# A change to a kernel

A Trainium2 kernel in raw Bass for eight cores. Each change is traced through the code before it is run; then its result is given, and at the end why.

## The inputs

From the reference program:

~~~python
D_MODEL = 2048
BATCH = 1
SEQ = 512
DEPTH = 1
MEM_LEN = 256
N_HEADS_A = 8
N_KV_A = 2
HEAD_DIM_A = 128
ATTN_WIDTH = N_HEADS_A * HEAD_DIM_A
KV_WIDTH = N_KV_A * HEAD_DIM_A
IDX_HEADS = 16
IDX_DIM = 64
TOPK_MAX = 256
BLOCK_Q = 128
REL_BUCKETS = 32
REL_MAX_DIST = 128
SSM_WIDTH = D_MODEL // 4
SSM_GROUP = 16
SSM_GROUPS = SSM_WIDTH // SSM_GROUP
SSM_STATE = 64
X_HEADS = 4
X_HEAD_DIM = 128
X_WIDTH = X_HEADS * X_HEAD_DIM
D_FF = (11 * D_MODEL) // 4
CONV_WIDTH = 3
EPS = 1e-6
IN_SPLITS = (ATTN_WIDTH, KV_WIDTH, KV_WIDTH, IDX_HEADS * IDX_DIM, IDX_DIM, IDX_HEADS, SSM_WIDTH, D_MODEL, D_MODEL)
IN_COLS = sum(IN_SPLITS)
kernel_name = "hybrid_dsa_s5_gated_block"
~~~

The reference program's inputs, by name, type and shape, before any split over the cores:

~~~text
x: float32 [1, 512, 2048]
mem: float32 [1, 256, 2048]
rel_bias: float32 [32, 8]
norm_mix: float32 [1, 2048]
w_in: float32 [1, 2048, 7248]
ssm_lambda_re: float32 [1, 32, 64]
ssm_lambda_im: float32 [1, 32, 64]
ssm_log_dt: float32 [1, 32]
ssm_b_re: float32 [1, 32, 64, 16]
ssm_b_im: float32 [1, 32, 64, 16]
ssm_c_re: float32 [1, 32, 16, 64]
ssm_c_im: float32 [1, 32, 16, 64]
ssm_d: float32 [1, 32, 16]
ssm_w_glu: float32 [1, 512, 512]
ssm_b_glu: float32 [1, 512]
w_branch_a: float32 [1, 1024, 2048]
w_branch_b: float32 [1, 512, 2048]
w_out: float32 [1, 2048, 2048]
norm_cross: float32 [1, 2048]
norm_mem: float32 [1, 2048]
w_cross_q: float32 [1, 2048, 512]
w_cross_kv: float32 [1, 2048, 1024]
w_cross_o: float32 [1, 512, 2048]
norm_ffn: float32 [1, 2048]
w_up: float32 [1, 2048, 11264]
ffn_conv_w: float32 [1, 3, 11264]
ffn_conv_b: float32 [1, 11264]
w_down: float32 [1, 5632, 2048]
norm_final: float32 [2048]
~~~

## The kernel

This version passes the check below. Parts that the changes do not touch are left out, as marked.

~~~python
from contextlib import ExitStack
import numpy as np
import concourse.bass as bass
from concourse import mybir
F32 = mybir.dt.float32
F32R = mybir.dt.float32r
ALU = mybir.AluOpType
ACT = mybir.ActivationFunctionType
AX_X = mybir.AxisListType.X
CORES = 8
P = 128
D = 2048
T = 512
KD = D // P
M = 256
MT = M // P
HEADS, KVH, DH = 8, 2, 128
# ... lines 18 to 32 left out
OWN = T // CORES
HALO = 2
WIN = OWN + HALO
FIRST = T - WIN
G = 4
S = 32
SETS = 3
# ... lines 40 to 44 left out
KEYS = ID + IH + KVH * P
KEYS_AT = (0, ID + IH, ID + IH + P)
QT = T // P
PRE = QT - 1
# ... lines 49 to 73 left out
for _ in range(KD // 2):
    STREAM += [("keys", 2 * KEYS), ("q", WIDE), ("q", WIDE)]
for _ in range(KD // 2):
    STREAM += [("values", 2 * KVH * P), ("ga", WIDE), ("ga", WIDE)]
STREAM += ([("gb", WIDE)] * KD + [("m", SPLIT)] * KD
           + [("wa", WIDE)] * HEADS + [("glu", WIDE)] + [("wb", WIDE)] * SB + [("wo", WIDE)] * KD
           + [("cq", WIDE)] * 4 + [("co", WIDE)] * XH + [("up", WIDE)] * (UP_PASSES * KD + KD // 2) + [("down", WIDE)] * FB)
UNITS, SIZES, OFFSETS = {}, [], []
_at = 0
for _u, (_name, _n) in enumerate(STREAM):
    UNITS.setdefault(_name, []).append(_u)
# ... lines 85 to 87 left out
AT = {n: us[0] for n, us in UNITS.items()}
END = {n: us[-1] + 1 for n, us in UNITS.items()}
# ... lines 90 to 96 left out
def open_slots(u):
    name = STREAM[u][0]
    if u < AT["m"]:
        return range(RING + 1 if u >= END["values"] + RING else RING)
    if name == "m":
        return range(MEM_RING)
    x_slot = [X_SLOT] if u < AT["up"] + KD else []
# ... lines 104 to 114 left out
_early = list(range(AT["m"], AT["m"] + MEM_RING)) + list(range(END["m"], END["m"] + AHEAD))
LOADS = list(range(RING, AT["m"])) + sorted(_early, key=lambda u: BEFORE[u])
LOADS += [u for u in range(RING, len(STREAM)) if u not in LOADS]
SPLITS = [u for u, (n, _) in enumerate(STREAM) if n in ("s", "keys", "values", "m")]
POOL_LOWS = UNITS["m"][1::2]
DVE_LOWS = [u for u in SPLITS if u not in POOL_LOWS]
def layer(nc, wstream, xt, memt, params, xrows, gfinal, b_re, b_im, c_re, c_im, rel, onehot, strips, out):
    ctx = ExitStack()
    with ctx:
# ... lines 124 to 129 left out
        ring, ring_parts = sb_parts("ring", [RING, WIDE])
# ... lines 131 to 133 left out
        window = sb("window", [KD, WIN])
        norm = sb("norm", [T + QT])
# ... lines 136 to 144 left out
        queries = sb("queries", [SETS * HEADS * S + IH * WIN])
        keys_area = sb("keys_area", [KVH * T + QT * KVH * P])
        kt, vt = carve(keys_area, [KVH, T], [QT, KVH * P])
# ... lines 148 to 150 left out
        acc = sb("acc", [SETS, T])
# ... lines 152 to 154 left out
        wi_t, widx = sb("wi_t", [WIN]), sb("widx", [SETS, G])
        rel_sb = sb("rel_sb", [HEADS])[0:BUCKETS, :]
        small = sb("small", [128])
        s5p = sb("s5p", [24, ST])
        shapes = ([[ST * 2 * GC]] * 2 + [[2, ST, 2 * GC]] + [[2, SB, P]] * 6 + [[2, SB, PRE * 2 * GC]] + [[4, ST, LO]]
                  + [[2, SB, PRE, 2 * GC]] + [[4, ST, HI]] + [[2, SB, WIN]])
# ... lines 161 to 164 left out
        y_in = sb("y_in", [SB, WIN])
        y = sb("y", [SB, WIN])
        gel = sb("gel", [SB, WIN])
        x_hi = x_area_parts[:, :].rearrange("p (k t) -> p k t", k=KD)
        xg, x_lo = (a[:, :].rearrange("p (k t) -> p k t", k=KD) for a in (late, late_parts))
        rows, rows_x, biasm = carve(late, [SETS, T], [SETS, T], [KVH * SETS, T])
        sig_b, sig_a = (a.rearrange("p s c -> p (s c)")[:, 0:KD * WIN].rearrange("p (k t) -> p k t", k=KD) for a in (rows, rows_x))
        qt, qi = carve(queries, [SETS, HEADS, S], [IH, WIN])
# ... lines 173 to 182 left out
        kct = x_area[:, MEM_SLOTS * WIDE:MEM_SLOTS * WIDE + XH * M].rearrange("p (h m) -> p h m", h=XH)
        vct = x_area[:, MEM_SLOTS * WIDE + XH * M:MEM_SLOTS * WIDE + XH * M + MT * XH * P].rearrange("p (t c) -> p t c", t=MT)
        b_raw = keys_area[:, 0:2 * T].rearrange("p (n c) -> p n c", n=2)
        b_t = keys_area[:, 2 * T:3 * T]
        values = rows[:, 0:KVH, :].rearrange("p j t -> p (j t)")
# ... lines 188 to 194 stand in the diff
        mem_norm = sb("mem_norm", [M + MT])
        mem_sum, mem_sq = mem_norm[:, 0:M], relu
        mem_chain = acc[:, 0:2, 0:M + MT]
        work, mask, above = acc[0:SETS * S, 0, :], acc[0:SETS * S, 1, :], s_rows[0:SETS * S, 0, :]
        equal = s_rows[0:SETS * S, 1, :]
        prob_t = qi[:, :, :].rearrange("p h t -> p (h t)")[:, 0:2 * T].rearrange("p (b c) -> p b c", b=2)
        act_z = acc[:, :, :].rearrange("p s (k t) -> p s k t", k=KD)
        act_x = rows_x.rearrange("p s (k t) -> p s k t", k=KD)
        cq_rows, cq_t = relu[:, 0, 0:SETS * P], relu[:, 1, 0:SETS * P]
        xprob = acc[:, :, 0:M]
        xprob_t = window[:, :, :].rearrange("p k t -> p (k t)")[:, 0:SETS * MT * P].rearrange("p (s m) -> p s m", s=SETS)
        hidden, newest = carve(x_area[:, MEM_SLOTS * WIDE:], [FB, OWN], [2 * T])
        taps = [relu[:, :, :].rearrange("p a c -> p (a c)"), window[:, :, :].rearrange("p k t -> p (k t)"), newest]
        gate = kit
        padded, = carve(rest, [16, WIN])
# ... lines 210 to 219 left out
        def sem(name):
            if name not in sems:
                sems[name] = ctx.enter_context(nc.semaphore(name))
            return sems[name]
# ... lines 224 to 230 left out
        rcol = [norm[:, T + j:T + j + 1] for j in range(QT)]
        def features_of(banks, j):
            n = len(PARTS[j])
            return banks[j][:, 0:n * WIN].rearrange("p (b t) -> p b t", t=WIN)
        def query_moves(heads, src):
            own = src[:, :, HALO:WIN].rearrange("p h (s t) -> p h s t", t=S)
# ... lines 237 to 242 left out
        def filled(eng, name):
            n = fills[name]
            eng.wait_ge(sem(f"side_done{n % 2}"), n // 2 + 1)
            return bank[6 + n % 2]
        def read(ins, name):
            return ins.then_inc(sem(f"side_read{fills[name] % 2}"), 1)
# ... lines 249 to 264 left out
        def _(pe):
# ... lines 266 to 310 left out
            def feature_unit(name, k, rhs, banks, ready=lambda j: None):
                units = len(UNITS[name])
                w = need(UNITS[name][k])
                for j, blocks in enumerate(PARTS):
                    if k == 0:
                        ready(j)
                    for b in blocks:
                        at = (b - blocks.start) * WIN
                        for h in range(2):
                            c = b * P + h * HALF_P
                            ins = mm(banks[j][h * HALF_P:(h + 1) * HALF_P, at:at + WIN], w[:, c:c + HALF_P], rhs(k),
# ... lines 322 to 325 left out
            def window_at(k):
                return window[:, k, :]
            def turn_wi():
# ... lines 329 to 335 left out
            def s5_turn(q):
                def job():
                    pe.wait_ge(sem("powers_ready"), q + 1)
                    for n in range(2):
                        turn(f"powers{q}{n}", pw[:, n, :, :].rearrange("p j t -> p (j t)"), SB)
                return job
            def s5_past(q):
                def job():
                    pe.wait_ge(sem("s_kept"), QT)
                    for n in range(2):
                        copied(pe, f"powers{q}{n}")
                        b = fill(f"past{q}{n}")
                        for j in range(SB):
                            at = j * P + q * 2 * GC
                            ins = mm(b[:, j * PRE * 2 * GC:(j + 1) * PRE * 2 * GC], pw_t[:, n, j, :],
                                     s_rows[:, :, at:at + 2 * GC], True, True)
                        ended(ins, f"past{q}{n}")
                return job
            def s5_drive(q):
                def job():
                    copied(pe, "s_in")
                    r = slice(2 * GC * q, 2 * GC * (q + 1))
                    for n in range(2):
                        copied(pe, ("b_re", "b_im")[n])
                        b = fill(f"drive{q}{n}")
                        for j in range(SB):
                            ins = mm(b[:, j * P:(j + 1) * P], bbt[r, n, j, :], s_in[r, j, :], True, True)
                        ended(ins, f"drive{q}{n}")
                return job
            def s5_out(q):
                def job():
                    pe.wait_ge(sem("states_ready"), q + 1)
                    b = fill(f"y{q}")
                    r = slice(2 * GC * q, 2 * GC * (q + 1))
                    for j in range(SB):
                        for n in range(2):
                            ins = mm(b[r, j * WIN:(j + 1) * WIN], cc[:, n, j * SB + q, :], xs[:, n, j, :], n == 0, n == 1)
                    ended(ins, f"y{q}")
                return job
# ... lines 375 to 384 left out
            def add_heads():
                pe.wait_ge(sem("weighed"), SETS * G)
                b = fill("scores")
                for s in range(SETS):
                    ins = mm(b[S * s:S * (s + 1), :], same_token[:, 0:S], acc[:, s, :], True, True)
                ended(ins, "scores")
            def spread_mask(s):
                def job():
                    pe.wait_ge(sem("mask_done"), 1)
                    b = fill(f"mask{s}")
                    r = slice(S * s, S * (s + 1))
                    ended(mm(b[:, :], same_token[r, :], mask[r, :], True, True), f"mask{s}")
                return job
            TILES = [(kv, s) for s in range(SETS) for kv in range(KVH)]
            def logits(n):
                def job():
                    kv, s = TILES[n]
                    b = fill(f"logits{n}")
                    ended(mm(b[:, :], qt[:, s, kv * G:(kv + 1) * G, :].rearrange("p h t -> p (h t)"), kt[:, kv, :], True, True), f"logits{n}")
                return job
            def turn_prob(n):
                def job():
                    kv, s = TILES[n]
                    pe.wait_ge(sem("exp_done"), n + 1)
                    turn(f"prob{n}", biasm[:, kv * SETS + s, :], QT)
                return job
            def weigh(n):
                def job():
                    kv, s = TILES[n]
                    copied(pe, f"prob{n}")
                    b = fill(f"attn{n}")
                    for j in range(QT):
                        ins = mm(b[:, 0:P], prob_t[:, n % 2, j * P:(j + 1) * P], vt[:, j, kv * P:(kv + 1) * P],
                                 j == 0, j == QT - 1)
                    ended(ins, f"attn{n}")
                return job
            def mem_norms():
# ... lines 422 to 427 left out
            def keys_unit(u):
                w = need_parts(UNITS["keys"][u])
# ... lines 430 to 437 left out
            def values_unit(u):
                w = need_parts(UNITS["values"][u])
                for j in range(KVH):
# ... lines 441 to 443 left out
                    for i in range(2):
                        k, c = 2 * u + i, (i * KVH + j) * P
# ... lines 446 to 448 left out
            def sums_of_squares():
# ... lines 450 to 453 left out
                for j in range(QT):
                    ins = mm(b[:, j:j + 1], sumsq[:, j * P:(j + 1) * P], ones[:, 0:1], True, True)
                ended(ins, "norm_down")
            def bias_rows():
                pe.wait_ge(sem("s5_in"), 16 * 6)
                b = fill("bias_near")
                ended(mm(b[0:HEADS, :], rel_sb, onehot_sb[:, 0:T], True, True), "bias_near")
                b = fill("bias_far")
                ended(mm(b[0:HEADS, 0:P], rel_sb, onehot_sb[:, T:SPAN], True, True), "bias_far")
            pe.wait_ge(sem("ones_set"), 1)
            for u in range(KD // 2):
                w = need_parts(AT["s"] + u)
                for i in range(2):
                    k = 2 * u + i
                    pe.wait_ge(sem("x_lo_done"), k + 1)
                    for j in range(QT):
# ... lines 470 to 476 left out
            def turn_s():
                pe.wait_ge(sem("s_kept"), 1)
                turn("s_in", s_last, SB)
            def turn_b():
# ... lines 481 to 483 left out
            def turn_values():
                for j in range(KVH):
                    pe.wait_ge(sem("values_kept"), j + 1)
                    turn(f"values{j}", values[:, j * T:(j + 1) * T], QT)
            idx = [dots(s, r) for s in range(SETS) for r in range(G)]
# ... lines 489 to 495 stand in the diff
                feature_unit("q", k, window_at, q_bank, q_ready)
                for job in q_jobs.get(k, ()):
                    job()
            def ga_ready(j):
                if j == 0:
# ... lines 501 to 509 stand in the diff
                feature_unit("ga", k, window_at, ga_bank, ga_ready)
                for job in ga_jobs.get(k, ()):
                    job()
            def gb_ready(j):
                if j == 0:
# ... lines 515 to 529 stand in the diff
                part_ = [mem_parts[:, k // QUARTER % 3, n, k % QUARTER, :] for n in range(2)]
                for h in range(XH):
                    if k == 0 and h % 2 == 0:
                        pe.wait_ge(sem("gate_a_done"), h // 2 + 1)
                    three(memory_keys(h), [a[:, h * P:(h + 1) * P] for a in w], part_, k == 0 and h % 2 == 0,
                          k == KD - 1 and h % 2 == 1)
                for job in jobs.get(2 * k, ()):
# ... lines 537 to 543 left out
                for job in jobs.get(2 * k + 1, ()):
                    job()
            def wa_ready(j):
                pe.wait_ge(sem("gate_b_done"), len(PARTS))
                pe.wait_ge(sem("heads_turned"), KVH * SETS)
                if j == 2:
                    pe.wait_ge(sem("mem_keys"), 2)
            for k in range(HEADS):
                feature_unit("wa", k, lambda i: ya[:, i, :], wa_bank, wa_ready)
            pe.wait_ge(sem("gelu_done"), 1)
            pe.wait_ge(sem("mem_keys"), XH)
            w = need(AT["glu"])
            for blk in range(SB):
                for k in range(SB):
                    at = k * SSM + blk * P
                    ins = mm(glu_bank[:, blk * WIN:(blk + 1) * WIN], w[:, at:at + P], gel[:, k, :], k == 0, k == SB - 1)
# ... lines 560 to 577 left out
            run("wo", AT["wo"], KD, 1, T, lambda s, k: sig_b[:, k, START[s]:START[s] + S], right)
# ... lines 579 to 582 left out
            run("cq", AT["cq"], 4, 4, P, lambda s, k: act_x[:, s, k, :], left, ready=turned_rows("cross", res, "res_ready", 0),
# ... lines 584 to 610 left out
            run("co", AT["co"], XH, 1, T, lambda s, k: oc_t[:, s * P + k * S:s * P + (k + 1) * S], right)
            for p in range(UP_PASSES + 1):
# ... lines 613 to 621 left out
                run("up", AT["up"] + p * KD, KD if whole_pass else KD // 2, 1 if whole_pass else 2, T if whole_pass else T // 2,
# ... lines 623 to 629 left out
            run("down", AT["down"], FB, 1, T, lambda s, k: hidden[:, k, s * S:(s + 1) * S], left, sets=range(2),
# ... lines 631 to 633 left out
        def _(sp):
# ... lines 635 to 644 left out
            for u in LOADS:
                if BEFORE[u] is not None:
                    sp.wait_ge(sem("units_done"), BEFORE[u] + 1)
                elif SLOT[u] == X_SLOT:
                    used(sp, "values")
                elif SLOT[u] == FIRST_S5:
                    sp.wait_ge(sem("gelu_done"), 1)
                elif SLOT[u] == FIRST_LATE:
                    sp.wait_ge(sem("heads_turned"), KVH * SETS)
# ... lines 654 to 656 left out
                at = u - END["values"] - RING
                if 0 <= at < KVH * SETS:
                    if at == 0:
                        used(sp, "values")
                        sp.wait_ge(sem("strip_out"), 16)
# ... lines 662 to 666 left out
                if u == AT["m"] + QUARTER + MEM_RING - 1:
# ... lines 668 to 673 left out
        def _(dve):
# ... lines 675 to 702 left out
            def split_low(u):
                n = SIZES[u]
                dve.wait_ge(sem("w_hi"), SPLITS.index(u) + 1)
                nc.vector.tensor_tensor(low(u, n), slots[SLOT[u]][:, 0:n], high(u, n).bitcast(F32), ALU.subtract).then_inc(
                    sem("w_lo"), 1)
# ... lines 708 to 744 left out
            for k in range(KD):
# ... lines 746 to 748 left out
                if k % 2 == 0:
                    split_low(AT["s"] + k // 2)
# ... lines 751 to 757 left out
            b = filled(dve, "bias_near")
            read(nc.vector.tensor_copy(bias_row[:, 0:T], b[0:HEADS, :]), "bias_near")
            b = filled(dve, "bias_far")
            read(nc.vector.tensor_copy(bias_row[:, T:SPAN], b[0:HEADS, 0:P]), "bias_far")
            for u in range(2):
                split_low(UNITS["keys"][u])
            v, t = (a[:, 0:T + QT] for a in chain)
            b = filled(dve, "norm_along")
            read(nc.vector.tensor_scalar(v[:, 0:T], b[:, :], 1.0 / D, EPS, ALU.mult, ALU.add), "norm_along")
            b = filled(dve, "norm_down")
            read(nc.vector.tensor_scalar(v[:, T:], b[:, 0:QT], 1.0 / D, EPS, ALU.mult, ALU.add), "norm_down")
            copied(dve, "norm_along")
            copied(dve, "norm_down")
# ... lines 771 to 777 stand in the diff
                return a.rearrange("p (j c) -> p j c", c=2 * GC)
            br, bi, bt = by_tile(b_raw[:, 0, :]), by_tile(b_raw[:, 1, :]), by_tile(b_t)
            for dst, x_, y_, op in ((bb_re, br, bi, minus), (bb_im, bi, br, plus)):
                d = by_tile(dst[:, :])
                step(mult(d, x_, cr))
# ... lines 783 to 788 left out
            b = filled(dve, "s_in")
            read(nc.vector.tensor_copy(s_in[:, :, :], b[:, :].rearrange("p (j t) -> p j t", j=SB)), "s_in")
# ... lines 791 to 799 left out
            def turns(q):
                shape = [P, SB, HI, LO]
                def coarse(r):
                    return hi[:, 2 * r + 1, q::SB, :].unsqueeze(3).to_broadcast(shape)
                def fine(r):
                    return lo[:, 2 * r + 1, q::SB, :].unsqueeze(2).to_broadcast(shape)
                c, s, t1, t2 = (a.rearrange("p j (h l) -> p j h l", l=LO) for a in (cos, sin, s1, s2))
                dve.wait_ge(sem("tables_ready"), 1)
                go(mult(c, coarse(0), fine(0)))
                go(mult(t1, coarse(1), fine(1)))
                go(mult(s, coarse(1), fine(0)))
                go(mult(t2, coarse(0), fine(1)))
                gone()
                go(minus(c, c, t1))
                go(plus(s, s, t2))
                gone()
            def states(q, between=lambda: None):
                for n in range(2):
                    copied(dve, f"drive{q}{n}")
                go(mult(s1, sin, im))
                go(mult(s2, sin, re))
                gone()
                go(mult(re, cos, re))
                go(mult(im, cos, im))
                gone()
                go(plus(re, re, s1))
                go(minus(im, im, s2))
                gone()
                between()
                dve.wait_ge(sem("past_done"), q + 1)
                for j in range(SB):
                    mag = s5p[:, 18, SB * j + q:SB * j + q + 1].to_broadcast([P, P])
                    for n, (z, w) in enumerate(((s1, re), (s2, im))):
                        go(nc.vector.tensor_tensor_scan(z[:, j, :], mag, w[:, j, :], state[:, q % 2, n, j:j + 1], ALU.mult, ALU.add))
                gone()
                w = slice(P - WIN, P)
                c, s, zr, zi = cos[:, :, w], sin[:, :, w], s1[:, :, w], s2[:, :, w]
                xr, xi, t1, t2 = xs[:, 0, :, :], xs[:, 1, :, :], re[:, :, 0:WIN], im[:, :, 0:WIN]
                go(mult(xr, c, zr))
                go(mult(t1, s, zi))
                go(mult(xi, s, zr))
                go(mult(t2, c, zi))
                gone()
                go(minus(xr, xr, t1))
                nc.vector.scalar_tensor_tensor(out=xi, in0=xi, scalar=-1.0, in1=t2, op0=ALU.mult, op1=ALU.subtract).then_inc(
                    sem("states_ready"), 1)
                gone()
            def keep_y(q):
                b = filled(dve, f"y{q}")
# ... lines 849 to 860 stand in the diff
                w = slice(ID, ID + IH)
                mult(wi_t[w, :], keys_bank[0][w, FIRST:T], norm[w, FIRST:T]).then_inc(sem("wi_kept"), 1)
                mult(kit[0:ID, :], keys_bank[0][0:ID, :], norm[0:ID, 0:T]).then_inc(sem("keys_kept"), 1)
# ... lines 864 to 870 stand in the diff
                nc.vector.tensor_copy(dst, src).then_inc(sem("q_kept1"), 1)
            for h in range(2):
                r = slice(h * ID, (h + 1) * ID)
                nc.vector.tensor_copy(qi[r, h:HEADS:2, :], f[r, HEADS - PER_BANK:, :]).then_inc(sem("q_kept1"), 1)
            split_low(UNITS["values"][1])
            b = filled(dve, "wi_rows")
# ... lines 877 to 883 stand in the diff
                if i == 0:
                    nc.vector.reduce_sum(mem_sum, sq, AX_X).then_inc(sem("mem_sq_read"), 1)
                else:
                    step(nc.vector.reduce_sum(score[:, M:2 * M], sq, AX_X))
                    plus(mem_sum, mem_sum, score[:, M:2 * M]).then_inc(sem("mem_sq_read"), 1)
                dve.wait_ge(sem("mem_sq_read"), i + 1)
            def mem_low(i):
# ... lines 891 to 896 left out
            for s in range(SETS):
                for r in range(G):
                    n = s * G + r
                    copied(dve, f"dots{s}{r}")
                    if r == 0:
                        ins = nc.vector.tensor_scalar(acc[:, s, :], relu[:, n % 2, :], widx[:, s, r:r + 1], None, ALU.mult)
                    else:
                        ins = nc.vector.scalar_tensor_tensor(out=acc[:, s, :], in0=relu[:, n % 2, :], scalar=widx[:, s, r:r + 1],
# ... lines 905 to 912 stand in the diff
                used(dve, "values")
                for j in range(KVH):
                    mult(values[:, j * T:(j + 1) * T], values_bank[j][:, :], norm[:, 0:T]).then_inc(sem("values_kept"), 1)
            b = filled(dve, "scores")
            read(plus(score[Q, :], b[Q, :], causal), "scores")
            copied(dve, "scores")
            best = small[Q, 0:8]
            for i in range(TOPK // 8):
                src = score[Q, :] if i == 0 else work
# ... lines 922 to 938 stand in the diff
            step(nc.vector.tensor_scalar(above, score[Q, :], last, None, ALU.is_gt, ALU.add, accum_out=room))
            step(nc.vector.tensor_scalar(room, room, -1.0, float(TOPK), ALU.mult, ALU.add))
            step(nc.vector.tensor_scalar(equal, score[Q, :], last, None, ALU.is_equal))
            step(nc.vector.tensor_tensor_scan(mask, ones[Q, 0:1].to_broadcast([SETS * S, T]), equal, 0.0, ALU.mult, ALU.add))
            step(nc.vector.scalar_tensor_tensor(out=mask, in0=mask, scalar=room, in1=equal, op0=ALU.is_le, op1=ALU.mult))
# ... lines 944 to 946 left out
            for s in range(SETS):
                b = filled(dve, f"mask{s}")
                for kv in range(KVH):
# ... lines 950 to 952 left out
                    if kv:
                        read(ins, f"mask{s}")
                    else:
                        step(ins)
            TILES = [(kv, s) for s in range(SETS) for kv in range(KVH)]
            def shift(n):
                kv, s = TILES[n]
                tile = biasm[:, kv * SETS + s, :]
                b = filled(dve, f"logits{n}")
                copied(dve, f"mask{s}")
                read(nc.vector.tensor_tensor_reduce(out=tile, in0=b[:, :], in1=tile, scale=1.0, scalar=LOWEST, op0=ALU.add,
                                                    op1=ALU.max, accum_out=small[:, 16 + n:17 + n]), f"logits{n}")
                copied(dve, f"logits{n}")
                nc.vector.tensor_scalar(small[:, 24 + n:25 + n], small[:, 16 + n:17 + n], -1.0, None, ALU.mult).then_inc(
                    sem("shifted"), 1)
            def normalise(n):
                dve.wait_ge(sem("exp_done"), n + 1)
                step(nc.vector.reciprocal(small[:, 40 + n:41 + n], small[:, 32 + n:33 + n]))
                kv, s = TILES[n]
                b = filled(dve, f"attn{n}")
                read(nc.vector.tensor_scalar(head_out[:, n % 2, :], b[:, 0:P], small[:, 40 + n:41 + n], None, ALU.mult), f"attn{n}")
                copied(dve, f"attn{n}")
                blocks(ya[:, kv * G:(kv + 1) * G, START[s]:START[s] + S],
                       head_out[:, n % 2, :].rearrange("p (b t) -> p b t", t=S)).then_inc(sem("heads_turned"), 1)
                dve.wait_ge(sem("heads_turned"), n + 1)
            def mem_norms():
                b = filled(dve, "mem_norm")
                v, t = mem_chain[:, 0, :], mem_chain[:, 1, :]
                read(nc.vector.tensor_scalar(v, b[:, 0:M + MT], 1.0 / D, EPS, ALU.mult, ALU.add), "mem_norm")
                copied(dve, "mem_norm")
                inverse_root(mem_norm[:, :], v, t, "mem_norm_ready", 1)
            def gelu(part):
                t = spin[:, 0, :, 0:WIN]
# ... lines 986 to 994 left out
            def state_turn(q):
                turns(q)
                states(q)
            def memory(i):
                mem_squares(i)
# ... lines 1000 to 1015 stand in the diff
                for job, i in jobs.get(n, ()):
                    job(i)
            mem_norms()
            used(dve, "m")
# ... lines 1020 to 1034 left out
            def features(name, s, dst, gain):
                b = filled(dve, f"{name}{s}")[:, :].rearrange("p (i g t) -> p i g t", i=4, g=G)
                by = whole(gain).rearrange("p (g i) -> p i g", g=G).unsqueeze(3).to_broadcast([P, 4, G, S])
                read(mult(dst[:, s, :, :].rearrange("p (g i) t -> p i g t", g=G), b, by), f"{name}{s}")
# ... lines 1039 to 1048 left out
            def row_norm(name, dst, count):
                v, t = small[:, 80:83], small[:, 84:87]
                b = filled(dve, name)
                read(nc.vector.tensor_scalar(v, b[:, 0:SETS], 1.0 / D, EPS, ALU.mult, ALU.add), name)
# ... lines 1053 to 1062 left out
            for n in range(2):
                b = filled(dve, f"cross_logits{n}")
# ... lines 1065 to 1069 left out
            b = filled(dve, "cross_prob1")
            read(nc.vector.tensor_copy(xprob_t[:, 1, :], b[:, 0:MT * P]), "cross_prob1")
# ... lines 1072 to 1074 left out
            b = filled(dve, "cross_out")
            for s in range(SETS):
                ins = nc.vector.tensor_scalar(oc_rows[:, s * P:(s + 1) * P], b[:, s * P:(s + 1) * P], small[:, 60 + s:61 + s], None,
                                              ALU.mult)
                if s == SETS - 1:
                    read(ins, "cross_out")
# ... lines 1081 to 1125 left out
        def _(act):
# ... lines 1127 to 1131 left out
            def copy(out_, in_, scale=1.0):
                return nc.scalar.activation(out_, in_, ACT.Copy, scale=scale)
            def split_high(u):
                n = SIZES[u]
                act.wait_ge(sem(f"raw{SLOT[u]}"), 16 * USE[u])
                copy(high(u, n), slots[SLOT[u]][:, 0:n]).then_inc(sem("w_hi"), 1)
# ... lines 1138 to 1150 left out
            for k in range(KD):
# ... lines 1152 to 1155 left out
                if k % 2 == 0:
                    split_high(AT["s"] + k // 2)
                act.wait_ge(sem("xg_ready"), k + 1)
                copy(x_hi[:, k, :], xg[:, k, :]).then_inc(sem("x_hi_done"), 1)
                copy(window[:, k, :], xg[:, k, FIRST:T]).then_inc(sem("window_kept"), 1)
# ... lines 1161 to 1163 left out
            for u in range(2):
                split_high(UNITS["keys"][u])
            root(norm[:, :])
            def s5_tables(q):
                for n in range(2):
                    b = filled(act, f"powers{q}{n}")
                    read(copy(pw_t[:, n, :, :], b[:, :].rearrange("p (j t) -> p j t", j=SB)), f"powers{q}{n}")
            def s5_past(q):
                for n in range(2):
                    b = filled(act, f"past{q}{n}")
                    if q:
                        act.wait_ge(sem("ends_done"), q)
                    read(copy(vsum[:, n, :, :, :].rearrange("p j m c -> p (j m c)"), b[:, 0:SB * PRE * 2 * GC]), f"past{q}{n}")
            def s5_drive(q):
                for n in range(2):
                    b = filled(act, f"drive{q}{n}")
                    if q:
                        act.wait_ge(sem("states_ready"), q)
                    read(copy(bu[:, n, :, :], b[:, :].rearrange("p (j t) -> p j t", j=SB)), f"drive{q}{n}")
            copied(act, "bias_near")
            copied(act, "bias_far")
            act.dma_start(strips[:, :, 0:SPAN], bias_row.unsqueeze(1).to_broadcast([HEADS, S, SPAN])).then_inc(
                sem("strip_out"), 16)
            used(act, "s")
            act.wait_ge(sem("norm_done"), 1)
            for j in reversed(range(QT)):
                copy(s_last if j == PRE else s_rows[:, j, :], s_bank[j][:, :], rcol[j]).then_inc(sem("s_kept"), 1)
            def turn_b(_):
# ... lines 1192 to 1203 stand in the diff
            act.wait_ge(sem("keys_kept"), 1)
            act.dma_start(kit[ID:P, :], kit[0:ID, :]).then_inc(sem("index_keys"), 16)
            set_used(act, "q", 0)
            for dst, src in query_moves(slice(0, PER_BANK), features_of(q_bank, 0)):
                copy(dst, src).then_inc(sem("q_kept0"), 1)
            set_used(act, "q", 2)
            f = features_of(q_bank, 2)
            for h in range(2):
                r = slice(h * ID, (h + 1) * ID)
                copy(qi[r, HEADS + h:IH:2, :], f[r, :, :]).then_inc(sem("q_kept2"), 1)
            def score_dots(n):
                b = filled(act, f"dots{n // G}{n % G}")
# ... lines 1216 to 1225 stand in the diff
                for job, i in ga_turns.get(k, ()):
                    job(i)
            used(act, "values")
            for i in range(3):
                act.dma_start(mem_raw[:, i, 1, :, :], memt[:, QUARTER * i:QUARTER * (i + 1), :]).then_inc(sem(f"mem_in{i}"), 16)
# ... lines 1231 to 1239 stand in the diff
                    act.wait_ge(sem("mem_sq_read"), i)
                else:
                    act.wait_ge(sem("weighed"), SETS * G)
                nc.scalar.activation(mem_sq[:, :, :].rearrange("p a b -> p (a b)"),
                                     mem_raw[:, i % 3, 1, :, :].rearrange("p k m -> p (k m)"), ACT.Square).then_inc(
                    sem("mem_sq_done"), 1)
            def mem_high(i):
                for k in range(QUARTER):
                    ins = copy(mem_parts[:, i % 3, 0, k, :], mem_raw[:, i % 3, 1, k, :], col("g_mem", QUARTER * i + k))
# ... lines 1249 to 1256 stand in the diff
                tile = biasm[:, kv * SETS + s, :]
                act.wait_ge(sem("shifted"), n + 1)
                nc.scalar.activation(tile, tile, ACT.Exp, bias=small[:, 24 + n:25 + n],
                                     accum_out=small[:, 32 + n:33 + n]).then_inc(sem("exp_done"), 1)
            def keep_prob(n):
                b = filled(act, f"prob{n}")
                if n >= 2:
                    filled(act, f"attn{n - 2}")
                read(copy(prob_t[:, n % 2, :], b[:, :]), f"prob{n}")
            def gelu(_):
                act.wait_ge(sem("gelu_in"), 1)
                t = spin[:, 0, :, 0:WIN]
                nc.scalar.activation(gel[:, :, :], t, ACT.Sigmoid, scale=GELU_C).then_inc(sem("gelu_mid"), 1)
# ... lines 1270 to 1291 stand in the diff
                for job, i in turns.get(n, ()):
                    job(i)
            root(mem_norm[:, :])
            used(act, "m")
            act.wait_ge(sem("mem_norm_ready"), 1)
            for t in range(MT):
                copy(vct[:, t, :], mv_bank[t][:, :], mem_norm[:, M + t:M + t + 1]).then_inc(sem("mem_values"), 1)
            used(act, "glu")
            for j in range(SB):
                nc.scalar.activation(y_in[:, j, :], glu_bank[:, j * WIN:(j + 1) * WIN], ACT.Sigmoid,
# ... lines 1302 to 1312 left out
            for s in (0, 2):
                set_used(act, "cq", s)
                copy(cq_rows[:, s * P:(s + 1) * P], left[s][:, 0:P], small[:, 88 + s:89 + s]).then_inc(sem("cq_rows"), 1)
            for s in range(SETS):
                b = filled(act, f"cross_logits{s // 2}")
# ... lines 1318 to 1320 left out
                if s:
                    read(ins, f"cross_logits{s // 2}")
                else:
                    ins.then_inc(sem("cross_exp"), 1)
            for s in (0, 2):
                b = filled(act, f"cross_prob{s}")
                read(copy(xprob_t[:, s, :], b[:, 0:MT * P]), f"cross_prob{s}")
# ... lines 1328 to 1330 left out
            for p in range(UP_PASSES + 1):
# ... lines 1332 to 1335 left out
                for s in (0, 2):
                    if s == 0:
                        act.wait_ge(sem("up_set"), 2 * p + 1)
                    else:
                        act.wait_ge(sem("units_done"), AT["up"] + (KD * (p + 1) if p < UP_PASSES else KD * p + KD // 2))
                    if p:
                        act.wait_ge(sem("up_turned"), SETS * p)
                    copy(rows[:, s, 0:w], banks[s][:, 0:w], small[:, 92 + s:93 + s]).then_inc(sem(f"up_rows{s}"), 1)
# ... lines 1344 to 1351 left out
        def _(pool):
# ... lines 1353 to 1459 left out
            tt(y_in[:, :, :], s_in[:, :, P - WIN:P], whole("d_skip").unsqueeze(2).to_broadcast([P, SB, WIN]), ALU.mult).then_inc(
# ... lines 1461 to 1510 left out
def weight_stream(w_in, w_glu, w_a, w_b, w_out, w_q, w_kv, w_o, w_up, w_down):
    cuts = np.cumsum([HEADS * DH, KVH * DH, KVH * DH, IH * ID, ID, IH, SSM, D, D])
# ... lines 1513 to 1517 left out
    arrays = {"s": tiles(s, 2), "keys": tiles(np.concatenate([ki, wi, k], axis=1), 2), "values": tiles(v, 2),
              "q": tiles(np.concatenate([q, qi], axis=1), 1), "ga": tiles(ga, 1), "gb": tiles(gb, 1), "m": tiles(w_kv, 1),
              "wa": tiles(w_a[rows_of_heads(HEADS)], 1), "glu": tiles(w_glu, 4), "wb": tiles(w_b, 1), "wo": tiles(w_out, 1),
# ... lines 1521 to 1524 left out
    return np.concatenate([np.ascontiguousarray(units[name][UNITS[name].index(u)]).reshape(-1)
# ... lines 1526 to 1538 left out
def kernel(**inputs):
# ... lines 1540 to 1591 left out
    strips = nc.dram_tensor("strips", (HEADS, S, PITCH), F32, kind="Internal").ap()
# ... lines 1593 to 1596 left out
~~~

## The check

Each version is built for the chip and then run in the instruction-level simulator with its race detector on. The run must end, and the outputs must be finite and agree with the reference within bounds. A version can fail by a data race, a semaphore race, a deadlock, NaN or inf, wrong values, a read of memory that it has not written, or a refusal by the build. The simulator fills memory that was never written with NaN and refuses most reads of bytes that still belong to an earlier tile. The race detector takes semaphore waits and drains, with what follows from them, as order. Queue order serves between TensorE's matmuls and transposes, except in the row-tile case below; on another engine it does not order a compute instruction's write after an earlier compute instruction's read, whatever the distance. It also counts as data races, when nothing orders them, two engines on one PSUM bank and 32-partition quadrant, reads included; two matmuls from different row tiles of one tiling mode into one bank and quadrant; and two Pool instructions in which different Q7 cores both read or both write the same 16 partitions, the cores being counted from each operand's start partition. A wait on an engine's compute instruction covers its earlier compute instructions. Most reads of SBUF or PSUM bytes last written under another tensor's name are refused, padding included.

## Change 1, to the kernel above

~~~diff
--- before.py
+++ after.py
@@ -188,7 +188,7 @@
         chain = [bu[:, :, :, :].rearrange("p n j t -> p (n j t)"), vsum[:, :, :, :, :].rearrange("p n j m c -> p (n j m c)")]
         s_last = score[:, :]
         res = s_rows
-        ya = window[:, 0:HEADS, :]
+        ya = acc[:, :, :].rearrange("p s c -> p (s c)")[:, SETS * T - HEADS * WIN:].rearrange("p (h t) -> p h t", t=WIN)
         sumsq, sqs = acc[:, 0, :], acc[:, 1:3, :]
         onehot_sb = relu[0:BUCKETS, :, :].rearrange("p a c -> p (a c)")[:, 0:SPAN]
         bias_row = pw_t[0:HEADS, :, :, :].rearrange("p n j t -> p (n j t)")[:, 0:SPAN]
@@ -489,7 +489,8 @@
             def q_ready(j):
                 pe.wait_ge(sem("window_ready"), 1)
                 pe.wait_ge(sem("s_kept"), j + 2)
-            q_jobs = {0: [turn_s, turn_b], 6: [s5_turn(0)], 7: [s5_past(0)], 8: [s5_drive(0)], 9: [s5_turn(1)], 13: [s5_past(1)]}
+            q_jobs = {0: [turn_s], 1: [turn_b], 3: [s5_turn(0)], 4: [s5_past(0)], 5: [s5_drive(0)], 6: [s5_turn(1)], 10: [s5_past(1)],
+                      13: [s5_turn(2)], 14: [s5_out(0)]}
             for k in range(KD):
                 if k % 2 == 0:
                     keys_unit(k // 2)
@@ -501,9 +502,8 @@
                     pe.wait_ge(sem("keys_kept"), 1 + KVH)
                 else:
                     pe.wait_ge(sem(f"q_kept{j - 1}"), QUERY_MOVES[j - 1])
-            ga_jobs = {0: [turn_wi, s5_out(0), s5_turn(2)], 1: [s5_drive(1)] + idx[0:2], 2: idx[2:5], 3: idx[5:8], 4: idx[8:11],
-                       5: idx[11:12] + [add_heads], 6: [s5_past(2)], 9: [s5_out(1), s5_turn(3)], 10: [s5_drive(2)],
-                       13: [s5_past(3)]}
+            ga_jobs = {0: [turn_wi, s5_past(2)], 1: idx[0:3], 2: idx[3:6], 3: idx[6:9], 4: idx[9:12], 5: [add_heads],
+                       6: [s5_drive(1)], 7: [s5_turn(3)], 12: [s5_past(3)]}
             for k in range(KD):
                 if k % 2 == 0:
                     values_unit(k // 2)
@@ -515,15 +515,15 @@
                     pe.wait_ge(sem("q_kept2"), QUERY_MOVES[2])
                 else:
                     pe.wait_ge(sem("values_kept"), j)
-            gb_jobs = {0: [turn_values], 7: [spread_mask(0), spread_mask(1)], 8: [spread_mask(2)], 10: [logits(0), logits(1)],
-                       13: [turn_prob(0), logits(2)], 14: [turn_prob(1)]}
+            gb_jobs = {1: [spread_mask(0), spread_mask(1)], 2: [spread_mask(2)], 3: [turn_values], 4: [logits(0), logits(1)],
+                       6: [turn_prob(0), logits(2)], 8: [turn_prob(1), weigh(0)], 9: [logits(3)], 10: [turn_prob(2), weigh(1)],
+                       11: [s5_out(1)], 12: [s5_drive(2)], 13: [logits(4)], 14: [turn_prob(3)], 15: [weigh(2)]}
             for k in range(KD):
                 feature_unit("gb", k, window_at, gb_bank, gb_ready)
                 for job in gb_jobs.get(k, ()):
                     job()
-            jobs = {0: [weigh(0)], 1: [logits(3)], 3: [turn_prob(2), weigh(1)], 5: [logits(4)], 6: [turn_prob(3)], 7: [weigh(2)],
-                    8: [s5_out(2)], 9: [logits(5)], 10: [turn_prob(4), s5_drive(3)], 11: [weigh(3)], 13: [turn_prob(5)],
-                    15: [weigh(4)], 18: [weigh(5)], 22: [s5_out(3)], 26: [mem_norms]}
+            jobs = {0: [logits(5)], 1: [turn_prob(4)], 2: [weigh(3)], 4: [turn_prob(5)], 6: [weigh(4)], 8: [weigh(5)],
+                    9: [s5_out(2)], 10: [s5_drive(3)], 20: [s5_out(3)], 28: [mem_norms]}
             for k in range(KD):
                 w = need_parts(AT["m"] + k)
                 pe.wait_ge(sem("mem_lo_done"), k // QUARTER + 1)
@@ -771,7 +771,6 @@
             inverse_root(norm[:, :], v, t, "norm_done", 1)
             mult(window[:, :, :], window[:, :, :], norm[:, FIRST:T].unsqueeze(1).to_broadcast([P, KD, WIN])).then_inc(
                 sem("window_ready"), 1)
-            split_low(UNITS["keys"][2])
             wide = [P, ST, 2 * GC]
             cr, ci = (sp_(j).unsqueeze(2).to_broadcast(wide) for j in (11, 12))
             def by_tile(a):
@@ -849,12 +848,13 @@
                 r = slice(2 * GC * q, 2 * GC * (q + 1))
                 dve.wait_ge(sem("skip_ready"), 1)
                 read(plus(y[r, :, :], b[r, 0:SB * WIN].rearrange("p (j t) -> p j t", j=SB), y_in[r, :, :]), f"y{q}")
-            for u in range(3, 5):
+            for u in range(2, 4):
                 split_low(UNITS["keys"][u])
             step(nc.vector.memset(qi[:, :, :], 0.0))
             turns(0)
-            for u in range(5, KD // 2):
+            for u in range(4, KD // 2):
                 split_low(UNITS["keys"][u])
+            states(0)
             split_low(UNITS["values"][0])
             def keep_keys():
                 used(dve, "keys")
@@ -864,7 +864,8 @@
                 for j in range(KVH):
                     nc.vector.scalar_tensor_tensor(out=kt[:, j, :], in0=keys_bank[1 + j][:, :], scalar=QS, in1=norm[:, 0:T],
                                                    op0=ALU.mult, op1=ALU.mult).then_inc(sem("keys_kept"), 1)
-            states(0, keep_keys)
+            keep_keys()
+            keep_y(0)
             set_used(dve, "q", 1)
             f = features_of(q_bank, 1)
             for dst, src in query_moves(slice(PER_BANK, HEADS), f[:, 0:HEADS - PER_BANK, :]):
@@ -877,7 +878,6 @@
             read(nc.vector.tensor_scalar(widx[:, :, :], b[:, 0:SETS * G].rearrange("p (s r) -> p s r", s=SETS), WSCALE, None,
                                          ALU.mult), "wi_rows")
             copied(dve, "wi_rows")
-            keep_y(0)
             def mem_squares(i):
                 dve.wait_ge(sem("mem_sq_done"), i + 1)
                 sq = mem_sq[:, :, :].rearrange("p a b -> p (a b)").rearrange("p (k m) -> p m k", k=QUARTER)
@@ -905,8 +905,8 @@
                                                              in1=acc[:, s, :], op0=ALU.mult, op1=ALU.add)
                     ins.then_inc(sem("weighed"), 1)
                     dve.wait_ge(sem("weighed"), n + 1)
-                    if n in (3, 9):
-                        split_low(UNITS["values"][2 + n // 6])
+                    if n in (3, 8, 11):
+                        split_low(UNITS["values"][2 + n // 4])
             Q = slice(0, SETS * S)
             causal = whole("causal", Q)
             def keep_values():
@@ -922,17 +922,9 @@
                 step(nc.vector.max(best, src))
                 if i < TOPK // 8 - 1:
                     step(nc.vector.match_replace(work, best, src, LOWEST))
-                if i == 0:
-                    split_low(UNITS["values"][4])
-                if i == 2:
-                    turns(1)
-                    states(1, lambda: split_low(UNITS["values"][5]))
-                    split_low(UNITS["values"][6])
-                if i == 4:
-                    keep_y(1)
-                if i == 5:
-                    split_low(UNITS["values"][7])
-                if i == 9:
+                if i in (2, 5, 8):
+                    split_low(UNITS["values"][5 + i // 3])
+                if i == 14:
                     keep_values()
             last, room = small[Q, 7:8], small[Q, 8:9]
             copied(dve, "past31")
@@ -1000,16 +992,22 @@
                 mem_low(i)
             memory(0)
             shift(0)
+            shift(1)
+            state_turn(1)
+            shift(2)
+            normalise(0)
+            memory(1)
+            shift(3)
+            normalise(1)
+            keep_y(1)
+            shift(4)
+            memory(2)
             split_low(AT["m"])
-            shift(1)
-            memory(1)
-            shift(2)
-            memory(2)
+            normalise(2)
             split_low(AT["m"] + 2)
-            jobs = {0: [(normalise, 0)], 1: [(shift, 3)], 3: [(normalise, 1)], 4: [(state_turn, 2)], 5: [(shift, 4)],
-                    7: [(normalise, 2)], 8: [(keep_y, 2)], 9: [(shift, 5)], 11: [(normalise, 3)], 13: [(mem_squares, 3)],
-                    15: [(mem_low, 3), (normalise, 4)], 16: [(state_turn, 3)], 18: [(normalise, 5)],
-                    22: [(keep_y, 3)], 23: [(gelu, 0)], 24: [(gelu, 1)]}
+            jobs = {0: [(shift, 5)], 2: [(normalise, 3)], 4: [(state_turn, 2)], 6: [(normalise, 4)], 8: [(normalise, 5)],
+                    9: [(keep_y, 2)], 12: [(mem_squares, 3)], 13: [(mem_low, 3)], 14: [(state_turn, 3)], 20: [(keep_y, 3)],
+                    21: [(gelu, 0)], 22: [(gelu, 1)]}
             for n in range(2 * KD):
                 if n % 4 == 0 and 2 < n // 2 + 2 < KD:
                     split_low(AT["m"] + n // 2 + 2)
@@ -1192,12 +1190,14 @@
                 for n, name in enumerate(("b_re", "b_im")):
                     b = filled(act, name)
                     read(copy(bbt[:, n, :, :], b[:, :].rearrange("p (j s) -> p j s", j=SB)), name)
-            act.wait_ge(sem("strip_out"), 16)
             highs = UNITS["keys"] + UNITS["values"]
-            q_turns = {0: (turn_b, 0), 6: (s5_tables, 0), 7: (s5_past, 0), 8: (s5_drive, 0), 9: (s5_tables, 1), 13: (s5_past, 1)}
+            q_turns = {1: (turn_b, 0), 3: (s5_tables, 0), 4: (s5_past, 0), 5: (s5_drive, 0), 6: (s5_tables, 1), 10: (s5_past, 1),
+                       13: (s5_tables, 2)}
             for k in range(KD):
                 if k % 2 == 0:
                     split_high(highs[k // 2 + 2])
+                if k == 3:
+                    act.wait_ge(sem("strip_out"), 16)
                 if k in q_turns:
                     job, i = q_turns[k]
                     job(i)
@@ -1216,10 +1216,9 @@
                 if n >= 2:
                     act.wait_ge(sem("weighed"), n - 1)
                 read(nc.scalar.activation(relu[:, n % 2, :], b[:, :], ACT.Relu), f"dots{n // G}{n % G}")
-            ga_turns = {0: [(s5_tables, 2)], 1: [(s5_drive, 1), (score_dots, 0), (score_dots, 1)],
-                        2: [(score_dots, n) for n in range(2, 5)], 3: [(score_dots, n) for n in range(5, 8)],
-                        4: [(score_dots, n) for n in range(8, 11)], 5: [(score_dots, 11)], 6: [(s5_past, 2)],
-                        9: [(s5_tables, 3)], 10: [(s5_drive, 2)], 13: [(s5_past, 3)]}
+            ga_turns = {0: [(s5_past, 2)], 1: [(score_dots, n) for n in range(3)], 2: [(score_dots, n) for n in range(3, 6)],
+                        3: [(score_dots, n) for n in range(6, 9)], 4: [(score_dots, n) for n in range(9, 12)],
+                        6: [(s5_drive, 1)], 7: [(s5_tables, 3)], 12: [(s5_past, 3)]}
             for k in range(KD):
                 if k % 2 == 0 and k // 2 + 2 < KD // 2:
                     split_high(UNITS["values"][k // 2 + 2])
@@ -1231,9 +1230,6 @@
             for j in range(len(PARTS)):
                 set_used(act, "ga", j)
                 nc.scalar.activation(part(sig_a, j), features_of(ga_bank, j), ACT.Sigmoid).then_inc(sem("gate_a_done"), 1)
-            for j in range(KVH):
-                b = filled(act, f"values{j}")
-                read(copy(vt[:, :, j * P:(j + 1) * P], b[:, :].rearrange("p (i c) -> p i c", i=QT)), f"values{j}")
             def mem_square(i):
                 act.wait_ge(sem(f"mem_in{i}"), 16)
                 if i:
@@ -1249,8 +1245,9 @@
                 ins.then_inc(sem("mem_hi_done"), 1)
             mem_square(0)
             mem_high(0)
-            for u in range(3):
-                split_high(AT["m"] + u)
+            for j in range(KVH):
+                b = filled(act, f"values{j}")
+                read(copy(vt[:, :, j * P:(j + 1) * P], b[:, :].rearrange("p (i c) -> p i c", i=QT)), f"values{j}")
             TILES = [(kv, s) for s in range(SETS) for kv in range(KVH)]
             def exp(n):
                 kv, s = TILES[n]
@@ -1270,22 +1267,29 @@
             act.wait_ge(sem("mask_done"), 1)
             act.dma_start(res[:, :, :], xrows).then_inc(sem("res_in"), 16)
             exp(0)
+            exp(1)
+            keep_prob(0)
             mem_square(1)
             mem_high(1)
-            exp(1)
-            keep_prob(0)
             exp(2)
+            keep_prob(1)
+            exp(3)
+            keep_prob(2)
             mem_square(2)
             mem_high(2)
-            keep_prob(1)
+            split_high(AT["m"])
+            s5_drive(2)
+            exp(4)
+            keep_prob(3)
+            for u in range(1, 3):
+                split_high(AT["m"] + u)
             for j in range(len(PARTS)):
                 set_used(act, "gb", j)
                 nc.scalar.activation(part(sig_b, j), features_of(gb_bank, j), ACT.Sigmoid).then_inc(sem("gate_b_done"), 1)
             act.wait_ge(sem("gate_b_done"), len(PARTS))
             act.dma_start(gfin, gfinal).then_inc(sem("gfin_in"), 16)
-            turns = {2: [(exp, 3), (keep_prob, 2)], 5: [(exp, 4)], 6: [(keep_prob, 3)], 9: [(exp, 5)],
-                     10: [(keep_prob, 4), (s5_drive, 3)], 12: [(mem_square, 3)], 13: [(keep_prob, 5), (mem_high, 3)],
-                     24: [(gelu, 0)]}
+            turns = {0: [(exp, 5)], 1: [(keep_prob, 4)], 4: [(keep_prob, 5)], 10: [(s5_drive, 3)], 11: [(mem_square, 3)],
+                     12: [(mem_high, 3)], 21: [(gelu, 0)]}
             for n in range(2 * KD):
                 if n % 2 == 0 and n // 2 + 3 < KD:
                     split_high(AT["m"] + n // 2 + 3)
~~~

### Trace

1. The hunks in diff order.
 - `ya` moves from `window` to the last 528 columns of `acc`.
 - `q_jobs`, `ga_jobs`, `gb_jobs` and the m-phase `jobs` on PE are reordered, so the fill order of banks 6/7 changes (`side_done`, `side_read`).
 - On DVE the low of keys 2 moves later. `states(0)` runs before `keep_keys()`, and `keep_y(0)` runs earlier.
 - The lows of the values units move: `n in (3, 8, 11)` with `2 + n // 4`, then `i in (2, 5, 8)` with `5 + i // 3`. `keep_values` moves to i == 14.
 - `state_turn(1)` and `keep_y(1)` come after the mask, and the `normalise` calls come earlier.
 - On ACT the `strip_out` wait moves to k == 3, the turns are re-timed, and the vt copies, `s5_drive(2)` and the m highs move.

2. `ya`. The flat start is 1536 - 8*66 = 1008, so it covers columns 496..511 of `acc` row 1 and all of row 2. `mask` is `acc[0:96, 1, :]`, flat 512..1023, so columns 1008..1023 are shared. Could `normalise(0)` overwrite a mask that PE still reads? `normalise(0)` needs `exp_done` and `attn0`. DVE has by then passed `filled(dve, "mask2")`, which follows the last `spread_mask` on PE. `mem_chain` covers 0..257 and 512..769, which does not meet 1008 and up. `xprob` does overlap, but its users follow the wa stage. No clash appears in the printed lines.

3. The moved `strip_out` wait. `bias_row` is a view of `pw_t`, which the strips DMA reads. The first ACT writer of `pw_t` is `s5_tables(0)`, now at k == 3, and `if k == 3: act.wait_ge(sem("strip_out"), 16)` stands above the job call. `turn_b` at k = 1 writes `bbt`. This order is kept.

4. `pw_t` reuse. PE order is turn 0 (q3), past 0 (q4), turn 1 (q6), past 1 (q10), turn 2 (q13), past 2 (ga0), turn 3 (ga7), past 3 (ga12). Each turn follows the previous past. The Trainium skill's TensorE page states that matmuls start and complete in program order, so `side_done` of a turn covers the earlier past reads.

5. Fill parity and deadlock around q13 to ga1. The fills are powers20, powers21, y0, wi_rows, past20, past21.
 - y0 waits for ACT's read of powers20 (k = 13). wi_rows waits for powers21.
 - past20 needs `keep_y(0)`, which DVE runs after `keep_keys()`. That call waits for keys, finished at unit 29, before `s5_out(0)` at q14.
 - past21 needs DVE's wi_rows read, which follows `split_low(UNITS["values"][1])`, whose high ACT makes at k = 14.
 - `s5_out(0)` needs `states(0)`, which needs the high of keys 7 from ACT k = 10.
 No cycle appears. The pool's order is left out.

6. `xs` reuse. `states(q)` overwrites what `s5_out(q-1)` reads. DVE order is `keep_y(0)`, `state_turn(1)`, `keep_y(1)`, `state_turn(2)` (n = 4), `keep_y(2)` (n = 9), `state_turn(3)` (n = 14). Each rewrite follows the read of y, so PE has finished. `s5_drive(2)` on ACT waits for `states_ready` 2, given by `state_turn(1)`, which of ACT's work needs only what ACT has issued before.

7. The lows of the values units, run by hand. Values 0 and 1 are split before `wi_rows`. In the weigh loop:
 - n = 3: 2 + 3 // 4 = 2, so values 2.
 - n = 8: 2 + 8 // 4 = 4, so values 4.
 - n = 11: 2 + 11 // 4 = 4, so values 4 again.
 In the top-k loop, i = 2, 5, 8 give 5, 6, 7. The sequence is 0, 1, 2, 4, 4, 5, 6, 7. Is values 3 split anywhere else? No other printed `split_low` names it, and the m splits use `AT["m"]`. In the old code n = 3 and 9 gave 2 and 3, then 4 to 7 followed, so each unit was split once.

8. Does a wait stop it? Each `split_low` adds 1 to `w_lo`, so eight increments still arrive. At n = 8 DVE waits for `w_hi` of values 4. ACT makes that at ga k = 4, before `score_dots` 9, and the dots already done suffice, so nothing hangs there. The body of `need_parts` is left out. If it counts `w_lo`, as the single counter suggests, values_unit(3) at ga6 is let through by the first split of values 4, and values_unit(4) by the second. A counter cannot tell which unit was split.

9. What PE reads for values 3. `low(u, n)` is left out. An s unit has n = 2 * 512 = 1024 columns, a q unit has 2048, and a slot is `[RING, WIDE]`. Three separate parts of 1024 do not fit in 2048, so if parts live in the slot, low most likely lies over the raw columns.
 - Values 3 would then use raw as its low: high + raw, about twice the weight.
 - Values 4 would have low replaced by low - high, so high + low' is close to zero.
 - Two of eight units of the v contraction, 512 of 2048 input rows, would be doubled or dropped. That is finite and far beyond rounding.
 - Were low a separate place, values 3 would take a stale residual, a smaller error.

10. Could the failure be a refused read instead? The DMA fills `slots`, while low is apparently under `ring_parts`. If those are two tensor names, PE's read for values 3, or DVE's second read of raw for values 4, would be refused. If `ring_parts` is a retyped view of `ring`, the read is allowed. `sb_parts` is left out. Other shared areas here are carved out of a single tensor, and `.bitcast(F32)` is used on high, which favours the view.

11. A race from the doubled split? The two writes of low for values 4 are separated by DVE's own waits on `weighed`. PE's read of that unit waits for the second increment. For values 3 the DMA write reaches PE through ACT's raw wait, `w_hi`, DVE and `w_lo`. All are ordered.

12. The remaining hunks. `keep_values` at i == 14 still precedes `gb_ready`'s needs, since DVE waits only for the values units there. `turn_values` at gb3 waits for `values_kept`. ACT copies vt before `exp(0)`, and the first `weigh` comes at gb8. Nothing further is found.

13. Weighing. The certain fault on every schedule is that values 3 has no low split and values 4 has two. It goes through without a hang or a race. The forecast is a finite but wrong v, and so wrong attention output. A refusal over the tensor name is the second possibility.

Verdict before the run: it gives wrong values (chance of passing: 4 in 100).

### Result

The version read memory that it had not written, or went out of bounds.

~~~text
RuntimeError: Attempt to read data for sbuf tensor ring (id: 6) accessed memory that's potentially conflicting with
  - ring_parts (line 125, 
~~~

## Trying a fix

Step 7 found the slip and step 10 this refusal: the message, cut after `line 125, `, names `ring` (id: 6) against `ring_parts`, likely DVE's second raw read for values 4. Divisor 5 instead of 4 gives units 2, 3, 4; the other printed unit formulas are right.

~~~diff
--- before.py
+++ after.py
@@ -907,5 +907,5 @@
                     dve.wait_ge(sem("weighed"), n + 1)
                     if n in (3, 8, 11):
-                        split_low(UNITS["values"][2 + n // 4])
+                        split_low(UNITS["values"][2 + n // 5])
             Q = slice(0, SETS * S)
             causal = whole("causal", Q)
~~~

At n = 3, 8, 11 the units become 2, 3, 4, and the top-k loop adds 5, 6, 7, so every values unit is split once and the count of `w_lo` is unchanged. ACT makes the high of values 3 at ga k = 2 and of values 4 at k = 4, before dots 9, so no wait closes a cycle. The left-out pool order and the new place of `ya` may hide a second fault. Chance of passing: 72 in 100.

The patched version passed the check.

By the formula, values 3 and 4 are now split once each. The passing run shows that this, the moved `ya`, the new job order and the left-out pool order together pass the check; no hunk was tested alone, and the patched version was not run on a chip. The patch cures the fault and gives up no part of the change. `n in (3, 7, 11)` with `2 + n // 4` would also give 2, 3, 4.

## Why change 1 failed

The check refuses most reads of bytes last written under another tensor's name. Each `split_low` call reads the raw weights through `slots` and writes the low part beside or over them; `low` is left out, but the refusal together with the repair places it over the raw columns. A single split per unit is therefore safe, and a repeat is not.

Before the change the weighing loop used `2 + n // 6` at n = 3 and 9, which gave values 2 and 3; separate calls split the other units, so each came once.

Without the refusal, by the code and with low over raw, unit 4's low would become low minus high and unit 3 would have raw in place of its low. The values would be wrong (not run).

The trace in hindsight. Step 7 found the cause. Step 10 went wrong: it raised the refusal, then set it aside because `.bitcast(F32)` on high "favours the view", and step 13 ranked wrong values first. That a view was meant was assumed.

The printed code hinted the other way. `ring, ring_parts = sb_parts("ring", [RING, WIDE])` gives two handles, apparently for one area, as `late` and `late_parts` are used; `sb_parts` itself is left out. The retyping of high back to F32 suggests that the parts handle has another type, while genuine shares are written with `carve` or slices. With the stated rule on names, step 9's own layout makes the second read of raw a refusal, which comes before any output can be compared.

Step 9 sized the parts by an s unit; a values unit is `2 * KVH * P` = 512 columns, and three such parts would fit in 2048. Its inference therefore depends on one common layout for all split units. "Goes through" in step 13 falls with step 10.

To carry over. When a change re-times an index formula for work done once per unit, list every value it yields, together with the units that the other calls handle, and check that each unit comes exactly once. If the work overwrites its own input under a second tensor name, expect a repeat to be refused at its read, before wrong values can show.
